# A change to a kernel

A Trainium2 kernel in raw Bass. Each change is traced through the code before it is run; then its result is given, and at the end why.

## The inputs

From the reference program:

~~~python
D_MODEL = 1024
BATCH = 1
SEQ = 256
DEPTH = 2
MEM_TOKENS = 256
GRID_W = 64
A_HEADS = 4
A_HEAD_DIM = D_MODEL // 8
A_WIDTH = A_HEADS * A_HEAD_DIM
A_CONV = 5
A_CHUNK = 128
B_HEADS = 8
B_HEAD_DIM = D_MODEL // 16
B_WIDTH = B_HEADS * B_HEAD_DIM
NA_ROWS = 8
NA_COLS = 16
C_HEADS = 8
C_HEAD_DIM = D_MODEL // 16
C_WIDTH = C_HEADS * 2 * C_HEAD_DIM
Q_BLOCK = 128
X_HEADS = 4
X_HEAD_DIM = D_MODEL // X_HEADS
FFN_HIDDEN = -(-8 * D_MODEL // (3 * 256)) * 256
ROPE_THETA = 10000.0
LN_EPS = 1e-5
DEEPNORM_ALPHA = (2 * DEPTH) ** 0.25
DEEPNORM_BETA = (8 * DEPTH) ** -0.25
N_EVEN = (DEPTH + 1) // 2
N_ODD = DEPTH // 2
EVEN_IN = 4 * A_WIDTH + 4 * A_HEADS + 3 * B_WIDTH
STATE_NEG = -1e30
CTX_LEN = 256
HEAD_DIM = 64
GROUP_W = D_MODEL // 4
N_HEADS = GROUP_W // HEAD_DIM
N_KV_HEADS = N_HEADS // 2
GQ = N_HEADS // N_KV_HEADS
KV_W = N_KV_HEADS * HEAD_DIM
IN_W = 5 * GROUP_W + 2 * (GROUP_W + 2 * KV_W)
SHORT_CONV = 3
CONF_CONV = 31
WINDOW = 128
N_EXPERTS = 16
EPS = 1e-6
def setup_inputs(seed=0):
    out = dict(first_inputs(seed))
    for name, value in second_inputs(seed + 1).items():
        if name != "x":
            out[name + "_2"] = value
    return out
def setup_inputs(seed=0):
    import zlib
    import numpy as np
    out = dict(_drawn_inputs(seed))
    spreads = {}
    factors = {'even_rpb': 8.0,
     'odd_lambda': 7.376,
     'odd_subln_g': 7.491,
     'ada_b_2': 3.68,
     'norm1_g_2': 8.0,
     'norm2_g_2': 45.183,
     'conv_b_b_2': 64.0,
     'conv_ln_g_2': 200.0,
     'conv_ln_b_2': 200.0,
     'sink_2': 8.0,
     'q_norm_g_2': 189.024,
     'k_norm_g_2': 64.0,
     'final_g_2': 200.0,
     'conv_b_w_2': 3.478}
    for name, (base, spread) in spreads.items():
        noise = np.random.default_rng([zlib.crc32(name.encode()), seed]).standard_normal(out[name].shape)
        drawn = base * np.exp(spread * noise) if base else spread * noise
        out[name] = __import__('jax').numpy.asarray(drawn.astype(out[name].dtype))
    for name, factor in factors.items():
        out[name] = (out[name] * factor).astype(out[name].dtype)
    return out
~~~

## The kernel

This version passes the check below. Parts that the changes do not touch are left out, as marked.

~~~python
import math
from contextlib import ExitStack
import numpy as np
import concourse.bass as bass
from concourse import mybir
F32 = mybir.dt.float32
F32R = mybir.dt.float32r
ALU = mybir.AluOpType
ACT = mybir.ActivationFunctionType
AX = mybir.AxisListType
P = 128
D = 1024
KC = D // P
# ... lines 14 to 17 left out
B_HEADS = 8
GRID_W, NA_ROWS, NA_COLS = 64, 8, 16
ROWS = SEQ // GRID_W
C_HEADS = 8
X_HEADS, X_HD = 4, 256
FFN = 2816
FC = FFN // P
ALPHA = (2 * DEPTH) ** 0.25
LN_EPS = 1e-5
LAM_INIT = 0.8 - 0.6 * math.exp(-0.3)
NEG = -1e30
EPS = 1e-6
HD = 64
N_HEADS = 4
NE = 16
CAP = 32
CONV_B = 31
PAD_B = CONV_B // 2
IN2_BLOCKS = (("b", 768, 1280), ("d", 1792, 2304), ("c", 1280, 1792), ("ab", 0, 512), ("ah", 512, 768))
UK, UN = 4, 512
RING = 12
MEM_HI, X_HI, HI_AT, HI_SLOTS, RAW_AT, RAW_SLOTS = 0, 1, 2, 4, 6, 6
COLS = {}
_at = 0
for _name, _n in (("conv", 40), ("subln", 1), ("n1", 16), ("n2", 16), ("cc", 16), ("conv_a", 12),
                  ("conv_b", 124), ("conv_bb", 4), ("cln_g", 4), ("cln_b", 4), ("qn", 2), ("kn", 2), ("ada_b", 96)):
    COLS[_name] = (_at, _n)
    _at += _n
NCOLS = _at
CONSTS = {}
_at = 0
for _name, _n in (("ident", 128), ("rot32", 128), ("rot16", 128), ("blk64", 128), ("ones", 128), ("cos1", 256),
                  ("sin1", 256), ("cos2", 256), ("sin2", 256), ("mlmask", 1024), ("winmask", 512),
                  ("namask", 64), ("iota", 32), ("sel4", 512)):
    CONSTS[_name] = (_at, _n)
    _at += _n
NCONST = _at
EVENTS = ("const_in", "ident_in", "cols_in", "gate_b_in", "gate_w_in", "sink_in", "x_in", "mem_in", "ctx_in", "nab_in", "ln_row_in", "final_row_in", "xT", "proj",
          "var", "rstd", "x_ready", "x_half", "x2", "conv", "silu", "gate_abs", "gate_exp", "gate_ln1", "gate_ln",
          "gate_rows", "gate_cols", "decay", "decay_exp", "nmax", "probs", "probs_exp",
          "probsT", "oT", "rope_out", "sq", "rms", "hid", "lam_in", "lam_sums", "lam_exps", "zero", "ssq", "sc_silu",
          "mods_rows", "mods", "diag", "gates_bc", "u_in", "uconv", "u_norm", "yb", "xhat", "hT", "hT_odd", "aff_exp", "w_hi", "w_lo", "xT_hi", "y_hi", "y_lo", "h_full", "h_hi", "gate_w_hi",
          "aff", "top", "out_dma", "ab_in", "logit_max", "router_in", "u_in2", "uvar", "ssq2", "short", "ssq_act", "spread", "folded", "x2_half", "xr", "routed", "mean_sq", "diag_read", "sel")
def weight_plan(w):
    units = []
    def block(key, mat, n0, n1, kc=KC):
        m = mat.rearrange("(c p) n -> p c n", p=P)
        for h in range(0, kc, UK):
            units.append((key + (h // UK,), m[:, h:min(h + UK, kc), n0:n1]))
    def matrix(key, mat, kc=KC):
        n = mat.shape[1]
        for b in range(0, n, UN):
            block(key + (b // UN,), mat, b, min(b + UN, n), kc)
    def halves_first(key, mat):
        m = mat.rearrange("(c p) n -> p c n", p=P)
        for h in range(2):
            for b in range(D // UN):
                units.append((key + (b, h), m[:, UK * h:UK * h + UK, UN * b:UN * b + UN]))
    def ada_half(layer, g, h):
        ada = w["ada_w_2"][layer].rearrange("(c p) n -> p c n", p=P)
        for j in range(4):
            c = 4 * g + j
            units.append((("ada", layer, g, h, j), ada[:, UK * h:UK * h + UK, UN * c:UN * c + UN]))
    e = w["even_w_in"][0]
    for b, n0 in enumerate((0, 512, 1024, 1536, 2064, 2576, 3088)):
        block(("even_in", b), e, n0, n0 + 512)
    for b in range(3):
        block(("mem_kv", 0, b), w["mem_wkv"][0], UN * b, UN * b + UN)
    halves_first(("even_out",), w["even_w_out"][0])
    for layer in range(DEPTH):
        if layer == 1:
            matrix(("odd_in",), w["odd_w_in"][0])
            block(("mem_kv", layer, 0), w["mem_wkv"][layer], 0, UN)
            matrix(("odd_out",), w["odd_w_out"][0])
        if layer == 0:
            block(("mem_kv", 0, 3), w["mem_wkv"][0], 3 * UN, 4 * UN)
        else:
            for b in range(1, 4):
                block(("mem_kv", layer, b), w["mem_wkv"][layer], UN * b, UN * b + UN)
        matrix(("mem_q", layer), w["mem_wq"][layer])
# ... lines 98 to 108 stand in the diff
        for b, n0, n1 in IN2_BLOCKS:
            block(("in2", layer, b), w["w_in_2"][layer], n0, n1)
        matrix(("out2", layer), w["w_out_2"][layer])
        units.append((("experts", layer), None))
    return units
def experts_per_group(layer):
    return 2 if layer == 0 else 4
def moe_units(layer):
    g = experts_per_group(layer)
    return [(name, q, j) for name in ("w_gate_2", "w_up_2", "w_down_2") for q in range(4) for j in range(g)]
def first_homes(layer):
    return ("ring",) * 12 + ("xT1", "xT0") if layer == 0 else ("ring",) * 8 + ("rows", "hat") + ("ring",) * 4 + ("xT1", "xT0")
class Marks:
    def __init__(self, table):
        self.table, self.seen, self.count = table, {}, {}
    def mark(self, kind, key, n=1):
        self.count[kind] = self.count.get(kind, 0) + n
        assert (kind, key) not in self.seen, (kind, key)
        self.seen[(kind, key)] = self.count[kind]
    def value(self, kind, key):
        return 1 if self.table is None else self.table[(kind, key)]
def build(nc, w, out, table, stop=None):
    marks = Marks(table)
    units = weight_plan(w)
    first2 = [key[0] for key, _ in units].index("in2")
    split_units = [u for u in range(first2) if units[u][0][0] != "ada"]
    place = {u: i for i, u in enumerate(split_units)}
    unit_at, n = {}, 0
    ring_pos, unit_of_pos = {}, []
    for key, _ in units:
        unit_at[key] = n
        count = 1 if key[0] != "experts" else len(moe_units(key[1])) * (NE // experts_per_group(key[1]))
        for k in range(count if n >= first2 else 0):
            if key[0] == "in2" or key[0] == "out2" or k >= len(first_homes(key[1])) or first_homes(key[1])[k] == "ring":
                ring_pos[n + k] = len(unit_of_pos)
                unit_of_pos.append(n + k)
        n += count
    with ExitStack() as ctx:
        def sb(name, shape):
            return ctx.enter_context(nc.sbuf_tensor(name, shape, F32))
        def sem(name):
            return ctx.enter_context(nc.semaphore(name))
        def both(name, shape):
            with nc.sbuf_tensor(name, shape, F32) as plain:
                pass
            return plain, ctx.enter_context(nc.sbuf_tensor(name + "_r", shape, F32R))
        ring, ring_r = both("ring", [P, RING, UK, UN])
        const = sb("const", [P, NCONST])
        cols = sb("cols", [P, NCOLS])
        router = sb("router", [P, DEPTH, KC, NE])
        gate_b = sb("gate_b", [4, 4])
        sink = sb("sink", [P, DEPTH, N_HEADS])
        x, x_r = both("x", [P, 4, D])
        xT, xT_r = both("xT", [P, KC, 2 * SEQ])
        arena, arena_r = both("arena", [P, 15488])
        stats = sb("stats", [P, 4, 2, 6])
        mv = sb("mv", [P, 4, 2])
        std = sb("std", [P, 4])
        rstd = sb("rstd", [P, 4])
        small = sb("small", [P, 2, 16])
        lam = sb("lam", [P, 8])
        aff = sb("aff", [P, T2, 2, 32])
        posT = sb("posT", [P, T2, 2, 32])
        bank = [ctx.enter_context(nc.psum_tensor(f"bank{i}", [P, 512], F32)) for i in range(8)]
        def aff_of(seqs):
            return aff[:, :, 0:seqs, 0:NE].rearrange("p t s e -> p s t e")
        def con(name):
            at, n = CONSTS[name]
            return const[:, at:at + n]
        def col(name, i=0, n=1):
            return cols[:, COLS[name][0] + i:COLS[name][0] + i + n]
        def area(at, *shape, of=arena):
            n = int(np.prod(shape))
            v = of[:, at:at + n]
            if len(shape) == 1:
                return v
            names = "abcd"[:len(shape)]
            return v.rearrange(f"p ({' '.join(names)}) -> p {' '.join(names)}", **dict(zip(names, shape)))
        ident = con("ident")
        decay = [area(1024, 2, 2, 256), area(3072, 2, 2, 256)]
# ... lines 189 to 223 left out
        y_hi = xT[:, 4:8, :]
# ... lines 225 to 259 left out
        def turned_rows(k):
            return xT[:, k % 4, :].rearrange("p (c k) -> p c k", c=4)
        def scalar_tiles(layer, kind, ts):
            return ts[:len(ts) // 2]
        def ctx_hat(t):
            return xT[:, 4 * (t - 2):4 * (t - 2) + 4, 0:SEQ]
# ... lines 266 to 292 left out
        def expert_home(layer, k):
            homes, v = first_homes(layer), ring_pos[unit_at[("experts", layer)]]
            if k < len(homes) and homes[k] != "ring":
# ... lines 296 to 299 left out
                else:
                    at = 4 * int(homes[k][2])
                    room = xT[:, at:at + 4, :].rearrange("p a b -> p (a b)").rearrange("p (c n) -> p c n", c=2)
# ... lines 303 to 325 left out
        def half(t, c, j, n0=0, n=SEQ):
            return t[64 * j:64 * j + 64, c, n0:n0 + n]
# ... lines 328 to 367 left out
        def _(pe):
            def open_bank(key, b):
                fills[key] = (b, filled[b] + 1)
                if filled[b]:
                    pe.wait_ge(bank_free[b], filled[b])
                filled[b] += 1
                return bank[b]
            dense = [0]
            def dense_bank(key):
                dense[0] += 1
                return open_bank(key, dense[0] % 4)
            side = [0]
            def side_bank(key):
                side[0] += 1
                return open_bank(key, 4 + side[0] % 4)
# ... lines 383 to 523 left out
            def scores(u):
                parts = 1 if u["keys"] == 256 else 2
                for part in range(parts):
                    b = open_bank(("s",) + u["key"] + (part,), 4 + u["n"] % 2 if parts == 1 else (4, 2)[u["n"] % 2] + part)
# ... lines 528 to 535 left out
            def turn(u):
                pe.wait_ge(*after("probs", u["key"]))
                pr = probs_of(u)
                for part in range(u["keys"] // 256):
                    key = ("pT",) + u["key"] + (part,)
                    b = open_bank(key, (6, 1)[part])
# ... lines 542 to 546 left out
            def values(u):
                pe.wait_ge(*after("probsT", u["key"]))
                b = open_bank(("o",) + u["key"], 7)
# ... lines 550 to 553 left out
                        mm = pe.matmul(b[p0:p0 + dv, 256 * i:256 * i + 256], u["v"][kb][:, i * dv:(i + 1) * dv],
                                       probsT_of(u)[:, kb, :], start=(kb == 0), stop=(kb == n - 1))
                mm.then_inc(bank_full[7], 1)
            def attend(us, score=scores, beside=iter(()), behind=None):
                for u in us[:2]:
                    score(u)
                for i in range(len(us) + 1):
                    if i + 2 < len(us):
                        score(us[i + 2])
                    next(beside, None)
                    if i < len(us):
                        turn(us[i])
                    if i:
                        values(us[i - 1])
                    if behind:
                        behind(i)
            pe.wait_ge(*after("ident_in", 0))
            pe.wait_ge(*after("x_in", 0))
            to_T(("xT", "in"), lambda t: x[:, t, :], range(T2))
            pe.wait_ge(*after("xT", ("in", T2 - 1, 1)))
            for b in (0, 1):
                project_T(("even_in", b), x_parts)
                if b == 0:
                    pe.wait_ge(*after("mem_in", 0))
                    to_T(("memT",), lambda t: mem_rows[:, t, :], range(T2))
            pe.wait_ge(*after("gate_w_hi", 0))
            for kind in range(2):
                g = dense_bank(("gates", kind))
                for d in range(2):
                    for c in range(KC):
                        at = slice(8 * kind + 4 * d, 8 * kind + 4 * d + 4)
                        mm = passes(g[0:4, 256 * d:256 * d + 256], (gate_w_hi[:, c, at], gate_w_lo[:, c, at]), x_parts(c),
                                    c == 0, c == KC - 1)
                mm.then_inc(bank_full[fills[("gates", kind)][0]], 1)
            project_rows(("even_in", 2), x_parts)
            project_T(("even_in", 3), x_parts)
            pe.wait_ge(*after("gate_rows", 0))
            g = open_bank(("gate_cols",), 7)
            for kind in range(2):
                for d in range(2):
                    for t in range(2):
                        at = 4 * (4 * kind + 2 * d + t)
                        mm = pe.transpose(g[:, at:at + 4], g_max[:, 2 * kind + d, t * P:t * P + P], ident[0:4, 0:4])
            mm.then_inc(bank_full[7], 1)
            def mlstm_scores(h):
                b = open_bank(("cb", h), 6)
                for d in range(2):
                    mm = pe.matmul(b[:, 256 * d:256 * d + 256], con("sel4")[0:4, P * h:P * h + P], g_c[:, d, :],
                                   start=True, stop=True)
                mm.then_inc(bank_full[6], 1)
                if h == 0:
                    pe.wait_ge(*after("silu", 7))
                b = open_bank(("s", "ml", h, 0), 4 + h % 2)
                for t in range(2):
                    mm = pe.matmul(b[:, 256 * t:256 * t + 256], qkT[:, h, t * P:t * P + P], qkT[:, 4 + h, :], start=True, stop=True)
                mm.then_inc(bank_full[4 + h % 2], 1)
            project_T(("even_in", 4), x_parts)
            pe.wait_ge(*after("const_in", 0))
            mlstm_scores(0)
            mlstm_scores(1)
            project_T(("even_in", 5), x_parts)
            turn(ml_units[0])
            mlstm_scores(2)
            project_rows(("even_in", 6), x_parts)
            values(ml_units[0])
            turn(ml_units[1])
            mlstm_scores(3)
            values(ml_units[1])
            for u in ml_units[2:]:
                turn(u)
                values(u)
            pe.wait_ge(*after("proj", ("even_in", 6, "out", 1)))
            pe.wait_ge(*after("xT", ("mem", T2 - 1, 1)))
            def memory_halves():
                for b in range(2):
                    yield from project_T_halves(("mem_kv", 0, b), m_parts)
                yield from project_rows_halves(("mem_kv", 0, 2), m_parts)
                yield from first_halves(("even_out",))
            attend(na_units, beside=memory_halves())
            pe.wait_ge(*after("oT", ("na", B_HEADS - 1)))
            def out_proj(key, kc=KC, src=y_parts, ready=None, tile_ready=None):
                for nb in range(2):
                    project_rows(key + (nb,), src, kc, ready=ready if nb == 0 else None, tile_ready=tile_ready if nb == 0 else None)
            def norm_T(i):
                for t in range(T2):
                    for h in range(2):
                        pe.wait_ge(*after("x_ready" if h else "x_half", (i, t)))
                        b = side_bank(("xT", i, t, h))
                        for c in range(4):
                            mm = pe.transpose(b[:, P * c:P * c + P], x[:, t, (4 * h + c) * P:(4 * h + c + 1) * P], ident)
                        mm.then_inc(*filled_now(("xT", i, t, h)))
            def ada_rows(l, g, h):
                key = ("ada", l, g)
                if h == 1:
                    b = bank_of(key)
                else:
                    b = open_bank(key, 5 + g) if g else dense_bank(key)
                ws = [weights(key + (h, j)) for j in range(4)]
                for k in range(UK):
                    for j in range(4):
                        mm = pe.matmul(b[32 * j:32 * j + 32, :], scT[:, UK * h + k, :], ws[j][:, k],
                                       start=(h == 0 and k == 0), stop=(h == 1 and k == UK - 1))
                if h == 0:
                    half_through(("ada", l, g, 0), 3, mm)
                else:
                    mm.then_inc(*filled_now(key))
                for j in range(4):
                    last_reader[unit_at[key + (h, j)]] = last_fill[0] if h else (half_read, halves_read[0])
            def ada_T(l, g):
                pe.wait_ge(*after("mods_rows", (l, g)))
                b = open_bank(("modsT", l, g), 4)
                for q in range(4):
                    mm = pe.transpose(b[:, P * q:P * q + P], mods_rows[g % 2][:, P * q:P * q + P], ident)
                mm.then_inc(*filled_now(("modsT", l, g)))
            second_halves(("even_out",))
            for layer in range(DEPTH):
                if layer == 1:
                    pe.wait_ge(*after("xT", (2, T2 - 1, 1)))
                    for b in range(4):
                        project_T(("odd_in", b), x_parts)
                        for j in range(2):
                            i = 2 * b + j
                            pe.wait_ge(*after("proj", ("raw", i)))
                            r = open_bank(("rot", i), 4 + j)
                            pe.matmul(r[:, :], con("rot32"), raw.rearrange("p a b -> p (a b)"), start=True, stop=True)\
                              .then_inc(*filled_now(("rot", i)))
                    for b in (4, 5):
                        project_rows(("odd_in", b), x_parts)
                    pe.wait_ge(*after("rope_out", 7))
                    pe.wait_ge(*after("proj", ("odd_in", 5, "out", 1)))
                    def diff_scores(u):
                        for m in range(2):
                            h = u["n"]
                            b = open_bank(("s",) + u["key"] + (m,), (4, 2)[h % 2] + m)
                            for t in range(2):
                                mm = pe.matmul(b[:, 256 * t:256 * t + 256], half(qT, h, m)[:, t * P:t * P + P],
                                               half(kT, h, m), start=True, stop=True)
                            mm.then_inc(*filled_now(("s",) + u["key"] + (m,)))
                    def value_rows(u):
                        pe.wait_ge(*after("probsT", u["key"]))
                        b = open_bank(("o",) + u["key"], (7, 1)[u["n"] % 2])
                        for t in range(T2):
                            for kb in range(2):
                                mm = pe.matmul(b[:, P * t:P * t + P], probsT_of(u)[:, kb, P * t:P * t + P], u["v"][kb],
                                               start=(kb == 0), stop=(kb == 1))
                        mm.then_inc(*filled_now(("o",) + u["key"]))
                    def turn_o(t):
                        for g in range(2):
                            pe.wait_ge(*after("oT", ("o_norm", g, t)))
                            b = dense_bank(("oT", g, t))
                            for h in range(4):
                                mm = pe.transpose(b[:, P * h:P * h + P], o_rows[:, t, 512 * g + P * h:512 * g + P * h + P], ident)
                            mm.then_inc(*filled_now(("oT", g, t)))
                    for u in diff_units[:2]:
                        diff_scores(u)
                    for i in range(C_HEADS + 1):
                        if i + 2 < C_HEADS:
                            diff_scores(diff_units[i + 2])
                        if i < C_HEADS:
                            turn(diff_units[i])
                        if i:
                            value_rows(diff_units[i - 1])
                    memory = project_T_halves(("mem_kv", layer, 0), m_parts, new_bank=side_bank)
                    for t in range(T2):
                        next(memory)
                        turn_o(t)
                    out_proj(("odd_out",), tile_ready=lambda t: pe.wait_ge(*after("y_lo", (1, t))))
                n0 = 3 * layer
                if layer == 1:
                    project_T(("mem_kv", layer, 1), m_parts, new_bank=side_bank)
                for b in range(2 + (layer == 0), 4):
                    project_rows(("mem_kv", layer, b), m_parts, new_bank=side_bank)
                norm_T(n0)
                pe.wait_ge(*after("xT", (n0, T2 - 1, 1)))
                for b in range(2):
                    project_T(("mem_q", layer, b), x_parts)
                if layer == 0:
                    pe.wait_ge(*after("sc_silu", 0))
                ada_rows(layer, 0, 0)
                pe.wait_ge(*after("proj", ("mem_q", layer, 1, "out", 1)))
                first = first_halves(("mem_o", layer))
                def behind_head(i):
                    if i == 1:
                        ada_rows(layer, 0, 1)
                    elif i >= 3:
                        pe.wait_ge(*after("oT", (f"mem{layer}", 1)))
                        next(first)
# ... lines 741 to 753 stand in the diff
                ada_T(layer, 2)
                def hidden_ready(c):
                    if c % 2 == 0:
                        pe.wait_ge(*after("hid", (layer, c // 2)))
                if layer == DEPTH - 1:
                    project_rows(("down", layer, 0), hid_T, FC, ready=hidden_ready)
                    for t in (2, 3):
                        pe.wait_ge(*after("xhat", (0, 0, t)))
                    for j in range(4):
                        b = open_bank(("hc", j), 4 + j)
                        for c in (2 * j, 2 * j + 1):
                            for t in (2, 3):
                                at = 256 * (c % 2) + P * (t - 2)
                                mm = pe.transpose(b[:, at:at + P], ctx_hat(t)[:, c // 2, P * (c % 2):P * (c % 2) + P], ident)
                        mm.then_inc(*filled_now(("hc", j)))
                    project_rows(("down", layer, 1), hid_T, FC)
                else:
                    out_proj(("down", layer), FC, hid_T, hidden_ready)
                if layer == 0:
                    norm_T(n0 + 2)
            if stop:
                return
            for layer in range(DEPTH):
                seqs = 2 if layer == 0 else 1
                n_tok = SEQ * seqs
                tiles = range(2 * seqs)
                def gate_rows_of(kind):
                    for s in range(seqs):
                        pe.wait_ge(*after("diag", (layer, kind, s)))
                        for h in range(2):
                            b = dense_bank(("gbc", layer, kind, s, h))
                            pe.matmul(b[:, :], con("ones"), (diag, diag_2)[s][:, 4 * h:4 * h + 4, :].rearrange("p a b -> p (a b)"),
                                      start=True, stop=True).then_inc(*filled_now(("gbc", layer, kind, s, h)))
                def gate_slots():
                    banks = [dense_bank(("gbc", layer, 1, h)) for h in range(2)]
                    pe.wait_ge(*after("sel", 0))
                    for s in range(seqs):
                        pe.wait_ge(*after("diag", (layer, 1, s)))
                        for h in range(2):
                            mm = pe.matmul(banks[h][:, :], sel[:, s] if seqs == 2 else con("ones"),
                                           diag_2[:, 4 * h:4 * h + 4, :].rearrange("p a b -> p (a b)"), start=(s == 0), stop=(s == seqs - 1))
                            if s == seqs - 1:
                                mm.then_inc(*filled_now(("gbc", layer, 1, h)))
                        if s < seqs - 1:
                            mm.then_inc(*signal("diag_read", layer))
                def chunk_half(name, b, wb, at, s, first):
                    for c in range(KC):
                        mm = pe.matmul(b[:, SEQ * s:SEQ * s + SEQ], wb(c)[:, at:at + P], xT[:, c, SEQ * s:SEQ * s + SEQ],
                                       start=(first and c == 0), stop=(not first and c == KC - 1))
                    return mm
                if layer == 0:
                    wb0 = w_block(("in2", layer, "b"))
                    early = [(name, at, dense_bank(("c", layer, name))) for name, at in CHUNKS.items() if name[0] == "b"]
                    pe.wait_ge(*after("hT_odd", "ctx"))
                    for name, at, b in early:
                        chunk_half(name, b, wb0, at - IN2_BLOCKS[0][1], 1, True)
                    for t in range(T2):
                        pe.wait_ge(*after("xhat", (layer, 0, t)))
                    for j in range(4):
                        b = open_bank(("h", layer, 0, j), 4 + j)
                        for c in (2 * j, 2 * j + 1):
                            for t in range(T2):
                                mm = pe.transpose(b[:, 256 * (c % 2) + P * t:256 * (c % 2) + P * t + P], xhat[:, t, P * c:P * c + P], ident)
                        mm.then_inc(*filled_now(("h", layer, 0, j)))
                    pe.wait_ge(*after("hT", (layer, 0, 2)))
                    pe.wait_ge(*after("hT_odd", (layer, 0, 3)))
                    for name, at, b in early:
                        chunk_half(name, b, wb0, at - IN2_BLOCKS[0][1], 0, False)\
                            .then_inc(bank_full[fills[("c", layer, name)][0]], 1)
                        last_fill[0] = full(("c", layer, name))
                else:
                    for t in range(4):
                        pe.wait_ge(*after("xhat", (layer, 0, t)))
                    for c in range(KC):
                        b = dense_bank(("h", layer, 0, c))
                        for t in range(4):
                            mm = pe.transpose(b[:, P * t:P * t + P], xhat[:, t, P * c:P * c + P], ident)
                        mm.then_inc(*filled_now(("h", layer, 0, c)))
                    pe.wait_ge(*after("hT", (layer, 0, KC - 2)))
                    pe.wait_ge(*after("hT_odd", (layer, 0, KC - 1)))
                def chunk(name, wb, at, n=n_tok):
                    b = dense_bank(("c", layer, name))
                    for c in range(KC):
                        mm = pe.matmul(b[:, 0:n], wb(c)[:, at:at + P], xT[:, c, 0:n], start=(c == 0), stop=(c == KC - 1))
                    mm.then_inc(*filled_now(("c", layer, name)))
                def queries(name, wb, j):
                    b = dense_bank(("c", layer, name))
                    for c in range(KC):
                        for v in range(2):
                            at = HD * (2 * v + j)
                            mm = pe.matmul(b[HD * v:HD * v + HD, 0:n_tok], wb(c)[:, at:at + HD], xT[:, c, 0:n_tok],
                                           start=(c == 0), stop=(c == KC - 1))
                    mm.then_inc(*filled_now(("c", layer, name)))
                def values2(name, wb, at):
                    b = dense_bank(("c", layer, name))
                    for t in range(4):
                        for c in range(KC):
                            mm = pe.matmul(b[:, P * t:P * t + P], xT[:, c, P * t:P * t + P], wb(c)[:, at:at + P],
                                           start=(c == 0), stop=(c == KC - 1))
                    mm.then_inc(*filled_now(("c", layer, name)))
                def square_sums2(names):
                    for name in names:
# ... lines 856 to 858 left out
                        b = open_bank(("qss", layer, name), 4 + i)
                        pe.matmul(b[:, 0:n], con("blk64"), sq[:, i, 0:n], start=True, stop=True).then_inc(*filled_now(("qss", layer, name)))
                def rotations(names):
                    for name in names:
                        pe.wait_ge(*(after("proj", ("qk", layer, name)) if name[0] == "c" else after("rms", ("qk", layer, name))))
                        b = open_bank(("rot2", layer, name), 6 + int(name[2]))
                        pe.matmul(b[:, 0:SEQ], con("rot16"), qk[:, QK_AT[name], 0:SEQ], start=True, stop=True)\
                          .then_inc(*filled_now(("rot2", layer, name)))
                def turn_conv():
                    for c in range(2):
                        pe.wait_ge(*after("uconv", (layer, c)))
                    for tp in range(seqs):
                        b = open_bank(("u", layer, tp), 4 + tp)
# ... lines 872 to 876 left out
                for blk, n0, n1 in IN2_BLOCKS:
# ... lines 878 to 900 left out
                    else:
                        for name, at in CHUNKS.items():
                            if n0 <= at < n1 and (layer, blk) != (0, "b"):
                                chunk(name, wb, at - n0)
# ... lines 905 to 922 left out
                logits = open_bank(("logits", layer), 6)
                n_half = len(tiles)
                def turn_rows(k):
                    nb, t = divmod(k, n_half)
                    pe.wait_ge(*after("x2" if nb else "x2_half", (layer, 0, t) if nb else (layer, t)))
                    b = open_bank(("xr", layer, k), 4 + k % 2)
# ... lines 929 to 975 left out
                def product(i, bi, dst, src, first):
                    for q in range(4):
# ... lines 978 to 983 left out
                        for c in range(2):
                            for nb in range(2):
                                for j in range(G):
                                    mm = pe.matmul(dst[nb][W * j:W * j + W, :], src[:, 2 * q + c, W * j:W * j + W],
                                                   rooms[j][:, c, UN * nb:UN * nb + UN], start=(q == c == 0),
# ... lines 989 to 1034 left out
        def _(sp):
            sp.dma_start(const[:, 0:P], w["consts"][:, 0:P]).then_inc(*signal("ident_in", 0, 16))
            sp.dma_start(x[:, 0:2, :], w["x"][0].rearrange("(t p) d -> p t d", p=P)).then_inc(*signal("x_in", 0, 16))
            def slot_before(u):
# ... lines 1039 to 1047 left out
                return unit_at[("mem_kv", DEPTH - 1, 3, 1)] if slot == MEM_HI else unit_at[("up", DEPTH - 1, FFN // UN, 1)]
# ... lines 1049 to 1101 left out
        def _(pool):
# ... lines 1103 to 1162 left out
            for layer in range(DEPTH):
# ... lines 1164 to 1180 left out
                for i in range(2):
# ... lines 1182 to 1185 left out
                    tmp = xT[:, i, 0:SEQ * seqs].rearrange("p (s k) -> p s k", k=SEQ)
# ... lines 1187 to 1196 left out
        def _(act):
# ... lines 1198 to 1256 left out
            def norm_T(i):
                for t in range(T2):
                    if i < 5:
                        to_T(("xT", i, t), (i, t), x_hi, t)
# ... lines 1261 to 1302 left out
            for t in range(T2):
                to_T(("xT", "in", t), ("in", t), x_hi, t)
# ... lines 1305 to 1368 left out
            for layer in range(DEPTH):
# ... lines 1370 to 1421 left out
                n0 = 3 * layer
                name = ("even_out", "odd_out")[layer]
                roots(n0, follow_blocks((name, 0), (name, 1)) if layer else follow_halves((name,)))
                for b in range(1 if layer else 3, 4):
                    evac_memory(layer, b)
                norm_T(n0)
# ... lines 1428 to 1443 left out
                roots(n0 + 1, follow_halves(("mem_o", layer)))
                norm_T(n0 + 1)
                if layer == DEPTH - 1:
                    act.wait_ge(*after("x_ready", (n0 + 1, T2 - 1)))
# ... lines 1448 to 1478 left out
                roots(n0 + 2, follow_blocks(("down", layer, 0), ("down", layer, 1)))
                norm_T(n0 + 2)
# ... lines 1481 to 1493 left out
            for layer in range(DEPTH):
# ... lines 1495 to 1512 left out
                def hidden_T(kind, ns):
                    for c in range(0, KC, 2):
                        act.wait_ge(*full(("h", layer, kind, c)))
                        for s in range(ns):
                            ins = act.activation(xT[:, c, SEQ * s:SEQ * s + SEQ], bank_of(("h", layer, kind, c))[:, SEQ * s:SEQ * s + SEQ],
# ... lines 1518 to 1525 left out
                else:
                    for j in (0, 2):
                        key = ("h", layer, 0, j)
                        act.wait_ge(*full(key))
                        for c in (2 * j, 2 * j + 1):
                            ins = act.activation(xT[:, c, 0:SEQ], bank_of(key)[:, 256 * (c % 2):256 * (c % 2) + 256],
# ... lines 1532 to 1637 left out
        def _(dve):
# ... lines 1639 to 1698 left out
            def rest_T(key, event, hi, lo, t):
                for h in range(2):
# ... lines 1701 to 1705 left out
                    done("xT", event + (h,))
            def norm_T(i):
                for t in range(T2):
                    rest_T(("xT", i, t), (i, t), x_hi, x_lo, t)
# ... lines 1710 to 1771 left out
            def gates():
                dve.wait_ge(*after("gate_b_in", 0))
                dve.wait_ge(*after("xT", ("mem", T2 - 1, 1)))
# ... lines 1775 to 1804 left out
            for t in range(T2):
                rest_T(("xT", "in", t), ("in", t), x_hi, x_lo, t)
# ... lines 1807 to 1877 left out
            for layer in range(DEPTH):
                n0 = 3 * layer
                if layer == 1:
# ... lines 1881 to 1957 left out
                    residual_norm(n0, ("odd_out",))
                norm_T(n0)
                attend(mem_units(layer))
                residual_norm(n0 + 1, ("mem_o", layer))
                norm_T(n0 + 1)
# ... lines 1963 to 1980 left out
                if layer == DEPTH - 1:
# ... lines 1982 to 1996 left out
                    for j in range(4):
                        key = ("hc", j)
                        dve.wait_ge(*full(key))
                        for c in (2 * j, 2 * j + 1):
                            ins = dve.tensor_scalar(xT[:, c, SEQ:2 * SEQ], bank_of(key)[:, 256 * (c % 2):256 * (c % 2) + 256], gain[:, 0, c, 1:2],
# ... lines 2002 to 2005 left out
                residual_norm(n0 + 2, ("down", layer))
                if layer == 0:
                    norm_T(n0 + 2)
            if stop:
                return
            def hidden_T(layer, kind, ns):
                for c in range(1, KC, 2):
                    key = ("h", layer, kind, c)
                    dve.wait_ge(*full(key))
                    for s in range(ns):
                        span = slice(SEQ * s, SEQ * s + SEQ)
                        ins = dve.tensor_scalar(xT[:, c, span], bank_of(key)[:, span], gain[:, kind, c, s:s + 1],
# ... lines 2018 to 2038 left out
            for layer in range(DEPTH):
# ... lines 2040 to 2047 left out
                else:
                    for j in (1, 3):
                        key = ("h", layer, 0, j)
                        dve.wait_ge(*full(key))
                        for c in (2 * j, 2 * j + 1):
                            ins = dve.tensor_scalar(xT[:, c, 0:SEQ], bank_of(key)[:, 256 * (c % 2):256 * (c % 2) + 256], gain[:, 0, c, 0:1],
# ... lines 2054 to 2336 left out
~~~

## The check

Each version is built for the chip and then run in the instruction-level simulator with its race detector on. The run must end, and the outputs must be finite and agree with the reference within bounds. A version can fail by a data race, a semaphore race, a deadlock, NaN or inf, wrong values, a read of memory that it has not written, or a refusal by the build. The simulator fills memory that was never written with NaN and refuses most reads of bytes that still belong to an earlier tile.

## Change 1, to the kernel above

~~~diff
--- before.py
+++ after.py
@@ -98,11 +98,12 @@
         for h in range(2):
             ada_half(layer, 0, h)
         halves_first(("mem_o", layer), w["mem_wo"][layer])
+        ada_half(layer, 1, 0)
         for b in range(0, FFN, UN):
             n = min(UN, FFN - b)
             block(("gate", layer, b // UN), w["ffn_w_gu"][layer], b, b + n)
             block(("up", layer, b // UN), w["ffn_w_gu"][layer], FFN + b, FFN + b + n)
-            if b // UN < 4:
+            if 0 < b // UN < 4:
                 ada_half(layer, 1 + b // UN // 2, b // UN % 2)
         matrix(("down", layer), w["ffn_w_down"][layer], FC)
     for layer in range(DEPTH):
@@ -741,13 +742,14 @@
                 attend(mem_units(layer), behind=behind_head)
                 pe.wait_ge(*after("oT", (f"mem{layer}", X_HEADS - 1)))
                 second_halves(("mem_o", layer))
+                ada_rows(layer, 1, 0)
                 norm_T(n0 + 1)
                 pe.wait_ge(*after("xT", (n0 + 1, T2 - 1, 1)))
                 for b in range(-(-FFN // UN)):
                     width = min(UN, FFN - b * UN)
                     project_T(("gate", layer, b), x_parts, width)
                     project_T(("up", layer, b), x_parts, width)
-                    if b < 4:
+                    if 0 < b < 4:
                         ada_rows(layer, 1 + b // 2, b % 2)
                     if b in (0, 2):
                         ada_T(layer, b // 2)
~~~

### Trace

1. The diff, hunk by hunk.
 - Hunk 1, `weight_plan`: `ada_half(layer, 1, 0)` (four units, `("ada", layer, 1, 0, 0..3)`) moves from behind `up` block 0 to directly behind `mem_o`. The condition becomes `0 < b // UN < 4`, where the loop's `b` steps by 512.
 - Hunk 2, PE stream: `ada_rows(layer, 1, 0)` moves from after `project_T(("up", layer, 0), ...)` to between `second_halves(("mem_o", layer))` and `norm_T(n0 + 1)`. It touches PSUM bank 6, `scT`, four ring units, `half_read`, `filled[6]` and `bank_free[6]`.

2. Do the plan and its consumption still agree? FFN = 2816 gives six blocks, b = 0..5. The new plan order is mem_o, ada(1,0), gate0, up0, gate1, up1, ada(1,1), gate2, up2, ada(2,0), gate3, up3, ada(2,1), and so on. The PE consumes `ada_rows(layer,1,0)` after mem_o, then at b=1 `ada_rows(layer,1,1)`, at b=2 (2,0) and at b=3 (2,1). The orders match and no unit is lost or doubled. The slot bookkeeping at lines 1039 to 1047 and 1049 to 1101 is left out, so nothing is concluded from it.

3. Is `scT` written before the moved read? In layer 0 the PE executes `pe.wait_ge(*after("sc_silu", 0))` before `ada_rows(layer, 0, 0)`, which comes earlier in the same stream. That wait covers the moved matmuls too. Layer 1 follows later still.

4. Which bank does the moved call hold, and for how long? With h = 0 and g = 1, `b = open_bank(key, 5 + g)` gives bank 6. Let F be `filled[6]` beforehand. `open_bank` waits `bank_free[6] >= F`, then sets `filled[6]` to F+1. Its earlier users include `turn` with `(6, 1)[part]` and side banks. Those groups are already finished on the PE, so this wait can be met by their evacuations.
 The h = 0 branch ends in `half_through(("ada", l, g, 0), 3, mm)`. Only the h = 1 branch runs `mm.then_inc(*filled_now(key))`. The last matmul of the group also has `stop=(h == 1 and k == UK - 1)`. So bank 6 is an open, unfinished group until `ada_rows(layer, 1, 1)` at b = 1.

5. What does the PE open next? `norm_T(n0 + 1)` runs over t in `range(T2)` and h in 0, 1. T2's definition is left out, but SEQ 256 over P 128 is two tiles, as the gate code's `for t in range(2)` shows with `t * P`. That makes four calls of `side_bank`. Each runs `side[0] += 1` and opens `4 + side[0] % 4`. Four consecutive counts visit 4, 5, 6 and 7 once each, whatever the starting count. For example, side 8 gives 5, 6, 7, 4. Bank 6 is therefore always among them.

6. Can that opening of bank 6 get past its wait? `filled[6]` is F+1, so the code emits `pe.wait_ge(bank_free[6], F+1)`. One release belongs to each fill; the first F fills supply F. The next must come from the evacuation of `("ada", layer, 1)` into `mods_rows`. Its body is left out, but its fill is announced on `bank_full[6]` only by the h = 1 matmul. On the printed PE stream that matmul lies after `norm_T`, the `xT` wait, gate0, up0, gate1 and up1. The PE's sequencer stands at the wait and issues nothing beyond it. The cycle is: PE waits for the ada release; the release waits for the ada fill; the ada fill waits for the PE.

7. Might `half_through` release the bank? It reports that weight slots were read: `last_reader[...] = (half_read, halves_read[0])`, a different semaphore. A release at that point would also lose the partial sum needed by h = 1, which fetches the same bank with `bank_of(key)` rather than opening it. Nothing printed lets it raise `bank_free[6]`.

8. How did the earlier order avoid this? There the hold ran from b = 0 to b = 1. Between those came `ada_T(layer, 0)` on bank 4 and gate and up projections with no `new_bank=side_bank` argument. Bank 6 was opened by none of the printed calls. `ada_rows(layer, 0, 0)` uses `dense_bank`, and its hold is unaffected by this diff.

9. Could a race or a bad value surface before the stall? The moved matmuls wait for their weights through `weights(...)` and for the earlier bank contents through `bank_free[6]`. No overwrite of bank 6 occurs, because the PE stops before the transpose. Shapes and operands are unchanged, so the hardware rules give the build no new reason to refuse.

10. Weighing: the plan reorder is consistent. The certain fault is the side bank of layer 0's `norm_T(1)` landing on bank 6, half-accumulated and unreleasable. It is met on every schedule, so the forecast is a hang.

Verdict before the run: it deadlocks (chance of passing: 3 in 100).

### Result

The version deadlocked.

~~~text
DeadlockException: Deadlock detected!
simulate(): machine quiescent with 27 timeline(s) still parked — deadlock:
  core 0 I-11246: parked on SemWait { wait: SyncWait { sync_type: semaphore, id: 156, ant_name: Some("w_hi"), wait_mode: sem_ge_imm, wait_value: Some(39), wait_reg: None }, receive_overhead_ns: 35 }
  core 0 I-12363: parked on SemWait { wait: SyncWait { sync_type: semaphore, id: 221, ant_name: Some("bank_full6"), wait_mode: sem_ge_imm, wait_value: Some(24), wait_reg: None }, receive_overhead_ns: 8 }
  core 0 I-14957: parked on SemWait { wait: SyncWait { sync_type: semaphore, id: 158, ant_name: Some("xT_hi"), wait_mode: sem_ge_imm, wait_value: Some(16), wait_reg: None }, receive_overhead_ns: 7 }
[cut]
~~~

## Trying a fix

Step 6 found this. `bank_full6` 24 is likely the transpose behind the unfinished ada fill, 23; `xT_hi` 16 its hi half; `w_hi` 39, by unit count, gate1's first, behind unread gate0. PE's line is cut. `norm_T(n0 + 1)` needs banks outside the hold: 0 to 3.

~~~diff
--- before.py
+++ after.py
@@ -640,5 +640,5 @@
                     for h in range(2):
                         pe.wait_ge(*after("x_ready" if h else "x_half", (i, t)))
-                        b = side_bank(("xT", i, t, h))
+                        b = (dense_bank if i % 3 == 1 else side_bank)(("xT", i, t, h))
                         for c in range(4):
                             mm = pe.transpose(b[:, P * c:P * c + P], x[:, t, (4 * h + c) * P:(4 * h + c + 1) * P], ident)
~~~

Indices 1 and 4 now use banks 0 to 3, so nothing opens bank 6 before the second ada half. Four openings leave both rotations unchanged modulo 4. The dense banks likely hold `mem_o` results, whose evacuation precedes the transposes on the vector and scalar streams. The moved ada read stays early, ahead of up0's likely slot reuse. The left-out evacuations must find banks by key, as the printed ones do. A pass is likely. Chance of passing: 85 in 100.

The patched version passed the check.

The pass confirms that moving `norm_T(n0 + 1)` off bank 6 lifts the stall; the patched version was not run on a chip. It cures the fault and keeps the whole change. It gives up the separate banks: these transposes now draw on the rotation of banks 0 to 3. "outside the hold: 0 to 3" is a choice, since banks 4, 5 and 7 are outside it too. That `mem_o` results occupy the dense banks, and that up0 reuses the slots of the moved ada units, remain guesses at left-out lines. The bank that `project_T` opens by default is also left out.

## Why change 1 failed

The rule comes from `open_bank`: each fill of a bank after its first waits for the releases of all earlier fills, in PE program order. A fill whose full signal stands later on the PE stream must not meet another opening of its bank first. Before the change, `norm_T(n0 + 1)` came ahead of the hold.

The semaphore cycle does not depend on the simulator, so a chip would hang too (not run); the Trainium skill's hang guide names an unsatisfiable set of semaphore waits as a usual cause.

The trace in hindsight. Steps 4 to 6 decided it, and recounted, the residues and the order of the PE calls hold. Step 6 relied on the left-out evacuation into `mods_rows`, and step 7 on the unprinted body of `half_through`; the deadlock, and its removal by keeping `norm_T(n0 + 1)` off bank 6, support both. The deadlock was reported by `simulate()`, so the build had already accepted the moved units. The patched version keeps the new unit order, so the doubt left in step 2 about slot bookkeeping closes for the simulator.

To carry over. Where opening a bank waits for the release of its earlier fill, and an edit changes which PE work stands between the first and the last part of a PSUM accumulation, list every bank opened on the PE queue between them, running any rotating bank counter through its residues, and check that none is the held bank.
